# A change to a kernel

A Trainium2 kernel in Tile. Each change is traced through the code before it is run; then its result is given, and at the end why.

## The reference

~~~python
import jax, jax.numpy as jnp
from jax import lax
import numpy as np
D_MODEL = 1024
BATCH = 1
SEQ = 2048
DEPTH = 1
GRID_W = 64
HEAD_DIM = 64
A_HEADS = D_MODEL // (2 * HEAD_DIM)
A_KV_HEADS = A_HEADS // 4
A_WINDOW = 128
A_BLOCK = 128
B_HEADS = D_MODEL // (2 * HEAD_DIM)
B_KH_MAX = 8
B_KW = 16
D_FF = 4 * D_MODEL
EPS = 1e-6
A_WIDTH = A_HEADS * HEAD_DIM
A_KV_WIDTH = A_KV_HEADS * HEAD_DIM
B_WIDTH = B_HEADS * HEAD_DIM
IN_WIDTH = A_WIDTH + 2 * A_KV_WIDTH + 3 * B_WIDTH + 2 * D_MODEL
kernel_name = "hybrid_window_gqa_natten_gated_encoder"
def rms_norm(x, g):
    xf = x.astype(jnp.float32)
    var = jnp.mean(xf * xf, axis=-1, keepdims=True)
    return (xf * lax.rsqrt(var + EPS)).astype(x.dtype) * g
def alibi_slopes(n):
    return 2.0 ** (-8.0 * jnp.arange(1, n + 1, dtype=jnp.float32) / n)
def windowed_gqa(q, k, v, sink):
    b, s, _, d = q.shape
    nb = s // A_BLOCK
    grp = A_HEADS // A_KV_HEADS
    qb = q.reshape(b, nb, A_BLOCK, A_KV_HEADS, grp, d)
    pad = ((0, 0), (A_BLOCK, A_BLOCK), (0, 0), (0, 0))
    kp = jnp.pad(k, pad)
    vp = jnp.pad(v, pad)
    slopes = alibi_slopes(A_HEADS).reshape(A_KV_HEADS, grp)
    sink_f = sink.astype(jnp.float32).reshape(A_KV_HEADS, grp)
    scale = d ** -0.5
    def block(i):
        qi = qb[:, i]
        ki = lax.dynamic_slice_in_dim(kp, i * A_BLOCK, 3 * A_BLOCK, axis=1)
        vi = lax.dynamic_slice_in_dim(vp, i * A_BLOCK, 3 * A_BLOCK, axis=1)
        q_pos = i * A_BLOCK + jnp.arange(A_BLOCK)
        k_pos = (i - 1) * A_BLOCK + jnp.arange(3 * A_BLOCK)
        dist = jnp.abs(q_pos[:, None] - k_pos[None, :])
        valid = (dist <= A_WINDOW) & (k_pos[None, :] >= 0) & (k_pos[None, :] < s)
        sc = jnp.einsum('bqkgd,bskd->bkgqs', qi, ki).astype(jnp.float32) * scale
        sc = sc - slopes[:, :, None, None] * dist.astype(jnp.float32)
        sc = jnp.where(valid, sc, -jnp.inf)
        sink_col = jnp.broadcast_to(sink_f[None, :, :, None, None], sc.shape[:-1] + (1,))
        p = jax.nn.softmax(jnp.concatenate([sc, sink_col], axis=-1), axis=-1)[..., :-1]
        return jnp.einsum('bkgqs,bskd->bqkgd', p.astype(v.dtype), vi)
    out = lax.map(block, jnp.arange(nb))
    return jnp.moveaxis(out, 0, 1).reshape(b, s, A_WIDTH)
def neighborhood_attn(q, k, v, rpb):
    b, s, h, d = q.shape
    rows = s // GRID_W
    kh = min(B_KH_MAX, rows)
    qg = q.reshape(b, rows, GRID_W, h, d)
    kg = k.reshape(b, rows, GRID_W, h, d)
    vg = v.reshape(b, rows, GRID_W, h, d)
    cols = jnp.arange(GRID_W)
    col_start = jnp.clip(cols - B_KW // 2, 0, GRID_W - B_KW)
    col_idx = col_start[:, None] + jnp.arange(B_KW)[None, :]
    dc = col_idx - cols[:, None] + (B_KW - 1)
    rpb_f = rpb.astype(jnp.float32)
    scale = d ** -0.5
    def row(r):
        r0 = jnp.clip(r - kh // 2, 0, rows - kh)
        kr = lax.dynamic_slice_in_dim(kg, r0, kh, axis=1)
        vr = lax.dynamic_slice_in_dim(vg, r0, kh, axis=1)
        kn = kr[:, :, col_idx]
        vn = vr[:, :, col_idx]
        qr = lax.dynamic_index_in_dim(qg, r, axis=1, keepdims=False)
        sc = jnp.einsum('bchd,brckhd->bhcrk', qr, kn).astype(jnp.float32) * scale
        dr = r0 + jnp.arange(kh) - r + (B_KH_MAX - 1)
        bias = rpb_f[:, dr[:, None, None], dc[None, :, :]]
        sc = sc + jnp.transpose(bias, (0, 2, 1, 3))[None]
        p = jax.nn.softmax(sc.reshape(b, h, GRID_W, kh * B_KW), axis=-1)
        p = p.reshape(b, h, GRID_W, kh, B_KW).astype(v.dtype)
        return jnp.einsum('bhcrk,brckhd->bchd', p, vn)
    out = lax.map(row, jnp.arange(rows))
    return jnp.moveaxis(out, 0, 1).reshape(b, s, B_WIDTH)
def setup_inputs(seed: int = 0) -> dict:
    key = jax.random.key(seed)
    ks = jax.random.split(key, 14)
    f32 = jnp.float32
    def nrm(k, shape, scale):
        return jax.random.normal(k, shape, f32) * scale
    return {
        "x": nrm(ks[0], (BATCH, SEQ, D_MODEL), 1.0),
        "norm_mix": 1.0 + nrm(ks[1], (DEPTH, D_MODEL), 0.02),
        "w_in": nrm(ks[2], (DEPTH, D_MODEL, IN_WIDTH), D_MODEL ** -0.5),
        "b_gate": nrm(ks[3], (DEPTH, 2 * D_MODEL), 0.01),
        "sink": nrm(ks[4], (DEPTH, A_HEADS), 0.5),
        "rpb": nrm(ks[5], (DEPTH, B_HEADS, 2 * B_KH_MAX - 1, 2 * B_KW - 1), 0.1),
        "w_proj_a": nrm(ks[6], (DEPTH, A_WIDTH, D_MODEL), A_WIDTH ** -0.5),
        "w_proj_b": nrm(ks[7], (DEPTH, B_WIDTH, D_MODEL), B_WIDTH ** -0.5),
        "w_out": nrm(ks[8], (DEPTH, D_MODEL, D_MODEL), D_MODEL ** -0.5),
        "norm_mlp": 1.0 + nrm(ks[9], (DEPTH, D_MODEL), 0.02),
        "w_up": nrm(ks[10], (DEPTH, D_MODEL, D_FF), D_MODEL ** -0.5),
        "w_down": nrm(ks[11], (DEPTH, D_FF, D_MODEL), D_FF ** -0.5),
        "norm_final": 1.0 + nrm(ks[12], (D_MODEL,), 0.02),
    }
def reference(x, norm_mix, w_in, b_gate, sink, rpb, w_proj_a, w_proj_b, w_out,
              norm_mlp, w_up, w_down, norm_final):
    b, s, _ = x.shape
    sizes = [A_WIDTH, A_KV_WIDTH, A_KV_WIDTH, B_WIDTH, B_WIDTH, B_WIDTH, D_MODEL, D_MODEL]
    offsets = [int(o) for o in np.cumsum(sizes)[:-1]]
    for l in range(DEPTH):
        h = rms_norm(x, norm_mix[l])
        z = h @ w_in[l]
        q_a, k_a, v_a, q_b, k_b, v_b, g_a, g_b = jnp.split(z, offsets, axis=-1)
        y_a = windowed_gqa(q_a.reshape(b, s, A_HEADS, HEAD_DIM),
                           k_a.reshape(b, s, A_KV_HEADS, HEAD_DIM),
                           v_a.reshape(b, s, A_KV_HEADS, HEAD_DIM), sink[l])
        y_b = neighborhood_attn(q_b.reshape(b, s, B_HEADS, HEAD_DIM),
                                k_b.reshape(b, s, B_HEADS, HEAD_DIM),
                                v_b.reshape(b, s, B_HEADS, HEAD_DIM), rpb[l])
        gates = jax.nn.sigmoid((jnp.concatenate([g_a, g_b], axis=-1) + b_gate[l])
                               .astype(jnp.float32)).astype(x.dtype)
        merged = (gates[..., :D_MODEL] * (y_a @ w_proj_a[l])
                  + gates[..., D_MODEL:] * (y_b @ w_proj_b[l]))
        x = x + merged @ w_out[l]
        h2 = rms_norm(x, norm_mlp[l])
        x = x + jnp.square(jax.nn.relu(h2 @ w_up[l])) @ w_down[l]
    return rms_norm(x, norm_final)
_drawn_inputs = setup_inputs
def setup_inputs(seed=0):
    import zlib
    import numpy as np
    out = dict(_drawn_inputs(seed))
    spreads = {}
    factors = {'norm_mix': 8.0,
     'b_gate': 39.19,
     'sink': 8.0,
     'rpb': 6.998,
     'norm_mlp': 9.203,
     'norm_final': 8.252}
    for name, (base, spread) in spreads.items():
        noise = np.random.default_rng([zlib.crc32(name.encode()), seed]).standard_normal(out[name].shape)
        drawn = base * np.exp(spread * noise) if base else spread * noise
        out[name] = __import__('jax').numpy.asarray(drawn.astype(out[name].dtype))
    for name, factor in factors.items():
        out[name] = (out[name] * factor).astype(out[name].dtype)
    return out
~~~

## The kernel

This version passes the check below. Parts that the changes do not touch are left out, as marked.

~~~python
from contextlib import ExitStack, nullcontext
import concourse.bass as bass
import concourse.tile as tile
from concourse import mybir
from concourse.masks import make_identity
from concourse._compat import with_exitstack
F32 = mybir.dt.float32
F32R = mybir.dt.float32r
AF = mybir.ActivationFunctionType
ALU = mybir.AluOpType
PSUM = bass.MemoryType.PSUM
DRAM = bass.MemoryType.DRAM
D = 1024
# ... lines 14 to 16 left out
BH = 8
FF = 4096
EPS = 1e-6
P = 128
KC = D // P
# ... lines 22 to 28 left out
O_QA, O_KA, O_VA, O_QB, O_KB, O_VB, O_GA, O_GB = 0, 512, 640, 768, 1280, 1792, 2304, 3328
# ... lines 30 to 41 left out
    off, at = {}, 0
# ... lines 43 to 58 left out
    at = 0
# ... lines 60 to 76 left out
def encoder_layer(ctx, tc, x, norm_mix, w_in, b_gate, sink, rpb, w_pa, w_pb, w_out,
                  norm_mlp, w_up, w_down, norm_final, dist_a, mask_b, out):
    nc = tc.nc
    V, A, G, PE, SY = nc.vector, nc.scalar, nc.gpsimd, nc.tensor, nc.sync
    def pool(name, side=None, space=None, stack=None):
# ... lines 82 to 86 left out
        return (stack or ctx).enter_context(tc.tile_pool(name=name, bufs=1, **kw))
    def pools(stack, side, tags, name):
        return {t: pool(f"{name}_{t}", side=side, stack=stack) for t in tags}
    cp = pool("cp", side="left")
    cr = pool("cr", side="right")
# ... lines 92 to 94 left out
    def psum(tag, bufs):
        n_ps[0] += 1
        return pps[tag].tile([P, 512], F32, tag=tag, bufs=bufs, name=f"{tag}_{n_ps[0]}")
    n_t = [0]
    def T(pl, shape, dt, tag, bufs):
        n_t[0] += 1
        pl = pl[tag] if isinstance(pl, dict) else pl
        return pl.tile(shape, dt, tag=tag, bufs=bufs, name=f"{tag}_{n_t[0]}")
    ident = cp.tile([P, P], F32, name="ident")
    make_identity(nc, ident)
# ... lines 105 to 112 stand in the diff
    def flipped(t):
        (step, n), _ = t.ap
        return bass.AP(t.tensor, t.offset + P - 1, [[step, n], [P, 4], [-16, 8], [-1, 16]])
    def bcast(ap1d, n):
        return bass.AP(ap1d.tensor, ap1d.offset, [[0, P], [1, n]])
    qs_a = [[dp.tile([P, 4, 8, P], F32, name=f"qs_a{g}{m}") for m in range(2)] for g in range(2)]
    ks_a = [dp.tile([2, P, S // 2], F32, name=f"ks_a{m}") for m in range(2)]
    vs_a = [dp.tile([2, P, 8, P], F32, name=f"vs_a{m}") for m in range(2)]
    qs_b = [dp.tile([2, P, 4, 4, P], F32, name=f"qs_b{t}") for t in range(4)]
    ks_b = [dp.tile([2, P, S], F32, name=f"ks_b{t}") for t in range(4)]
    vs_b = [dp.tile([4 * GW, 4, 512], F32, name=f"vs_b{t}") for t in range(4)]
    h1d = [dp.tile([D, BT], F32, name=f"h1d{b}") for b in range(2)]
    zg = [[dp.tile([2, D, BT], F32, name=f"zg{b}")] for b in range(NB)]
    y_a = [dp.tile([256, S], F32, name=f"y_a{g}") for g in range(2)]
    y_b = [dp.tile([P, S], F32, name=f"y_b{t}") for t in range(4)]
    x2d = [dp.tile([BT, D], F32, name=f"x2d{b}") for b in range(NB)]
    tabs = [dp.tile([BH, T_ROWS * w], F32, name=f"tab{n}") for n, w in enumerate((24, 32, 24))]
# ... lines 130 to 132 left out
    def flush(keep=0, queue=A):
        while len(pending) > keep:
            queue.dma_start(*pending.pop(0))
    def split_weights(raw, hl, eng):
        A.copy(hl[:, 0], raw)
        eng.tensor_tensor(out=hl[:, 1], in0=raw, in1=hl[:, 0].bitcast(F32), op=ALU.subtract)
# ... lines 139 to 142 left out
        at = 0
# ... lines 144 to 147 left out
    def split_slice(raw, eng=None):
        hl = T(wp, [P, 2, KC, P], F32R, "whl", 2)
        split_weights(raw, hl, eng or G)
# ... lines 151 to 153 left out
    def mm3(ps, lh, ll, rh, rl, first, last):
        PE.matmul(ps, lh, rh, start=first, stop=False)
        PE.matmul(ps, lh, rl, start=False, stop=False)
        return PE.matmul(ps, ll, rh, start=False, stop=last).ins
# ... lines 158 to 161 left out
    def feature_steps(ps, hl, pages):
        hi, lo = pages
        for k in range(KC):
            issued[0] = mm3(ps, hl[:, 0, k, :], hl[:, 1, k, :], hi[k // 4][:, k % 4, :], lo[k // 4][:, k % 4, :],
                            k == 0, k == KC - 1)
            if k == 3 and owed:
                owed.pop()()
# ... lines 169 to 171 left out
    def load_tile(pl, tag, bufs, rows):
        t = T(pl, [P, D], F32, tag, bufs)
        last_dma[0] = SY.dma_start(t, rows).ins
        return t
    def rstd_shared(pl, t):
        st = T(pl, [P, 4], F32, "st", 4)
        junk = T(pl, [P, 512], F32, "junk", 1)
        A.activation(junk, t[:, 0:512], AF.Square, accum_out=st[:, 0:1])
        other = T(pl, [P, 512], F32, "junkv", 1)
        V.tensor_tensor_reduce(out=other, in0=t[:, 512:1024], in1=t[:, 512:1024], scale=1.0, scalar=0.0,
                               op0=ALU.mult, op1=ALU.add, accum_out=st[:, 1:2])
        r = st[:, 2 : 3]
        V.scalar_tensor_tensor(out=r, in0=st[:, 0:1], scalar=D * EPS, in1=st[:, 1:2], op0=ALU.add, op1=ALU.add)
        G.tensor_tensor(out=r, in0=r, in1=power, op=ALU.pow)
        return r
    def rstd_of(pl, t, jp=None, mean=False):
        st = T(pl, [P, 4], F32, "st", 4)
        junk = T(pl if jp is None else jp, [P, 512], F32, "junk", 1)
        for n in range(2):
# ... lines 191 to 198 stand in the diff
        for t in tiles:
            if by_scalar:
                A.activation(t, t, AF.Copy, scale=rstd_of(pl, t, jp, True))
            else:
                V.tensor_scalar(t, t, rstd_of(pl, t, jp), float(D) ** 0.5, ALU.mult, ALU.mult)
    def turned_out(d, ht, tiles, g, gain=None, queue=None):
        hv = ht.rearrange("p (j t c) -> p t j c", j=8, t=4)
        for t in range(4):
            V.transpose(out=hv[:, t], in_=tiles[t][:, g * 256 : (g + 1) * 256].rearrange("p (j c) -> p j c", j=8))
# ... lines 208 to 218 left out
        V.transpose(out=t[:, 0:32], in_=t[:, 32:64])
# ... lines 220 to 227 left out
    def add(eng, out, a, b, op=ALU.add):
        return eng.tensor_tensor(out=out, in0=a, in1=b, op=op).ins
    casts, copied = [], [None]
    def split(src, hi, lo, eng):
        casts.append(A.copy(hi, src).ins)
        return eng.tensor_tensor(out=lo, in0=src, in1=hi.bitcast(F32), op=ALU.subtract).ins
# ... lines 234 to 239 left out
    def ring(stack, tag, shape, dt, bufs, side="right"):
        pl = pool(f"r_{tag}", side=side, stack=stack)
        return lambda: T(pl, shape, dt, tag, bufs)
    PAGE = [P, 4, BT]
    xf = x[0]
    s_z = ExitStack()
    s_zp = ExitStack()
# ... lines 247 to 251 left out
    def zbank(pl, bufs=1):
        n_ps[0] += 1
        return pl.tile([P, 512], F32, tag="b", bufs=bufs, name=f"zb_{n_ps[0]}")
    in_page = {n: ring(s_z, f"zh{n}", PAGE, F32R, 2, "left") for n in (1, 2, 6)}
    in_raw = ring(s_z, "zraw", PAGE, F32, 4, "left")
    s_x = ExitStack()
    xp = pools(s_x, "left", ("xin",), "x0")
# ... lines 259 to 265 left out
    s_kv = ExitStack()
    kvw = ring(s_kv, "kvw", [P, 4, 256], F32, 2)
    xp.update(pools(s_kv, "right", ("junk", "junkv", "st"), "x0"))
# ... lines 269 to 271 left out
        def tile(self, *a, **k):
            return zbank(tpool, 2)
    def x_tiles(pl, b, bufs):
        out = []
        for t in range(4):
            xt = T(pl, [P, D], F32, "xin", bufs) if t < bufs else in_v2[0]()
            if b > 1:
                for a in range(4):
                    r = b * BT + a * P + t * 32
                    SY.dma_start(xt[32 * a : 32 * a + 32], xf[r : r + 32])
            else:
                r = b * BT + t * P
                last_dma[0] = SY.dma_start(xt, xf[r : r + P]).ins
            out.append(xt)
# ... lines 286 to 294 left out
    def in_left(ws, w, skip=(), behind=None):
# ... lines 296 to 300 left out
        for n in ORDER:
            if n in skip:
                continue
            with tc.issue_after(behind[0]) if behind else nullcontext():
# ... lines 305 to 307 left out
                elif n == 6:
                    add(V, a21, a11, a21, ALU.subtract)
                    s2 = in_sum()[:, :, 0:w]
                    add(V, s2, a22, a21, ALU.subtract)
                elif n == 3:
                    add(V, a12, a12, s2, ALU.subtract)
            yield parts({1: a11, 2: a12, 5: s1, 6: s2, 7: a21, 4: a22, 3: a12}[n], V)
    def v_parts(col, b, vt, p2, v2):
        for t in range(4):
            issued[0] = PE.transpose(p2[:, t * P : (t + 1) * P], vt[:, t * P : (t + 1) * P], ident).ins
# ... lines 318 to 328 left out
        hi, lo = (vv[(slice(None),) * z + (n,)] for n in range(2))
        A.copy(hi.bitcast(F32R), p2v)
        V.tensor_tensor(out=lo.bitcast(F32R), in0=p2v, in1=hi, op=ALU.subtract)
        return out
    def qk_parts(col, b, src, t2):
        th, tl = t2[:, 0], t2[:, 1]
        if O_QB <= col < O_VB:
# ... lines 336 to 342 left out
            A.copy(hr, pv)
            V.tensor_tensor(out=lr, in0=pv, in1=hv, op=ALU.subtract)
        else:
            scale = 1.0 if col == O_KA else 0.125
            A.activation(th.bitcast(F32R), src, AF.Copy, scale=scale)
            last_low[0] = V.scalar_tensor_tensor(out=tl.bitcast(F32R), in0=src, scalar=scale, in1=th,
                                                 op0=ALU.mult, op1=ALU.subtract).ins
# ... lines 350 to 361 left out
    def in_result(col, b, src, in_psum):
# ... lines 363 to 366 left out
        if in_psum:
            t = in_e()[:, 0] if is_v(col) else in_c()
            A.copy(t, src)
# ... lines 370 to 376 left out
    def in_quad(c, w, lf, right, ybanks=ypool, zbanks=zpool):
# ... lines 378 to 380 left out
        for n in ORDER:
            hl, (rh, rl) = next(lf), right[n]
            for a in range(na):
# ... lines 384 to 394 left out
                if n == 1:
                    c1[a] = in_c()
                    copied[0] = A.copy(c1[a], ps).ins
# ... lines 398 to 414 left out
    def scaled(out, ps, k):
        A.activation(out, ps, AF.Copy, scale=g_mix[:, k : k + 1])
    def scaled_less(out, ps, k, t):
        return V.scalar_tensor_tensor(out=out, in0=ps, scalar=g_mix[:, k : k + 1], in1=t, op0=ALU.mult,
                                      op1=ALU.subtract)
# ... lines 420 to 432 left out
    with tc.issue_after(last_dma[0]), nc.allow_non_contiguous_dma(reason="small per-feature vectors"):
        SY.dma_start(bg[:, 0:16], b_gate[0].rearrange("(k p) -> p k", p=P))
        SY.dma_start(sink_t, bcast(sink[0], AH))
    for t in tiles[0]:
        V.tensor_scalar(t, t, rstd_shared(xp, t), float(D) ** 0.5, ALU.mult, ALU.mult)
    right = {n: (in_page[n](), in_page[n]()) for n in (1, 2)}
    tbanks = [(tpool, 2), (zpool[0], 1), (tpool, 2), (zpool[1], 1), (ypool[0], 1), (ypool[1], 1)]
    for k in range(KC):
        ps = zbank(*tbanks[k % 6])
        turned(ps, tiles[0], k)
        h, l = (t[:, k % 4] for t in right[1 + k // 4])
        scaled(h, ps, k)
        last_low[0] = scaled_less(l, ps, k, h.bitcast(F32)).ins
    sums0, sums1 = [last_low[0]], [None]
    t1, t3 = in_raw(), in_raw()
    quad0 = in_quad(*QUADS[0], in_left(ws0, P, behind=sums0), right, xpool[1:], xpool[:1])
    quad1 = in_quad(*QUADS[1], in_left(ws1, 256, behind=sums1), right)
# ... lines 450 to 452 left out
    for n, t in enumerate(tiles[1]):
        V.tensor_scalar(t, t, rstd_shared(xp, t), float(D) ** 0.5, ALU.mult, ALU.mult)
# ... lines 455 to 457 left out
    def operands2():
        while True:
            yield ops2.pop(0)
    quad2 = in_quad(*QUADS[2], operands2(), right)
    for p in range(2):
        t = T(xp, [P, D], F32, "xin", 8).rearrange("p (k c) -> p k c", k=4)
# ... lines 464 to 466 left out
        if p == 0:
            with tc.issue_after(last_part[0]):
                for o, h, l in zip(halves(t1), *map(halves, right[1])):
                    add(V, o, h.bitcast(F32), l.bitcast(F32))
        next(quad2)
    for n in (5, 3, 6):
        right[n] = (in_page[n](), in_page[n]())
    def page_parts(n, t, eng):
        for s, h, l in zip(halves(t), *map(halves, right[n])):
            split(s, h, l, eng)
    for k in range(KC):
# ... lines 478 to 485 left out
        else:
            h, l = (t[:, kk] for t in right[3])
# ... lines 488 to 493 left out
    for n in (7, 4):
        right[n] = (in_page[n](), in_page[n]())
# ... lines 496 to 498 left out
    for o, h, l in zip(halves(t1), *map(halves, right[2])):
        add(V, o, h.bitcast(F32), o, ALU.subtract)
# ... lines 501 to 511 left out
    s_v = ExitStack()
    in_v2.append(ring(s_v, "zv3", [P, 1024], F32, 2))
    ws = in_weights(*QUADS[2])
    def bias_tables():
        rp = rpb[0]
        for n, (w, lo_rel) in enumerate(((24, -8), (32, -8), (24, -15))):
            tb = in_e()[0:BH].rearrange("h a b -> h (a b)")[:, 0 : T_ROWS * w]
            tb3 = tb.rearrange("h (r w) -> h r w", w=w)
            G.memset(tb, 0.0)
# ... lines 521 to 523 left out
            G.tensor_scalar(tb, tb, 8.0, 1.0, ALU.mult, ALU.mult)
            SY.dma_start(tabs[n], tb)
    for q in range(2, len(QUADS)):
        if q == 5:
            s_v.close()
            in_v2.pop()
            xp = pools(s_z, "right", ("xin", "st"), "x2")
        if q == 7:
            bias_tables()
        del casts[:]
        lf = list(in_left(ws, 256, (1, 2) if q == 2 else ()))
        if q + 1 < len(QUADS):
            ws = in_weights(*QUADS[q + 1])
        if q in (5, 6):
            b = q - 3
            xt = x_tiles(xp, b, 3)
            if q == 5:
                normalised(xp, xt, Junk(), by_scalar=True)
# ... lines 542 to 548 stand in the diff
                turned_out(h1d[b - 2], in_e().rearrange("p k x -> p (k x)"), xt, n - 2)
    s_z.close()
    s_zp.close()
    s_pp = ExitStack()
    pps.update({t: pool(f"pp_{t}", space=PSUM, stack=s_pp) for t in ("mm", "s", "pt", "av", "av1")})
    s_w = ExitStack()
    wp = pools(s_w, "right", ("raw", "whl", "z"), "w")
    s_h = ExitStack()
    hpl = [pool(f"hT{n}", side="left", stack=s_h) for n in range(4)]
    s_a = ExitStack()
    ap_ = pools(s_a, "left", ("ka1", "va1", "qraw", "qa", "sta", "sa", "ya", "ph", "pl", "biasa1", "byhead", "ve"), "a")
    ap_.update(pools(s_a, "right", ("biasa0", "va0", "ka0"), "a"))
    hp = {}
    def h_pages(b):
        hi, lo = [], []
        for p in range(2):
            h, l = (T(hpl[2 * (b - 2) + p], PAGE, F32R, "hT", 2) for _ in range(2))
            for n, (hh, ll) in enumerate(zip(halves(h), halves(l))):
# ... lines 567 to 569 left out
                for k in range(2):
                    gain = g_mix[:, p * 4 + n * 2 + k : p * 4 + n * 2 + k + 1]
                    A.activation(hh[:, k], raw[:, k], AF.Copy, scale=gain)
                    V.scalar_tensor_tensor(out=ll[:, k], in0=raw[:, k], scalar=gain, in1=hh[:, k].bitcast(F32),
                                           op0=ALU.mult, op1=ALU.subtract)
            hi.append(h)
            lo.append(l)
        hp[b] = hi, lo
    h_pages(2)
    def qk_tile(col, scale, tiled=False):
        raw = load_slice([(cols(w_in[0], col), KC)])
        yield
        hl = split_slice(raw, V if col == O_KA else G)
# ... lines 583 to 590 left out
    def v_tile(col):
        raw = load_slice([(cols(w_in[0], col), KC)])
        yield
        hl = split_slice(raw, V if col == O_VA else G)
        yield
        for b in (2, 3):
# ... lines 597 to 599 left out
            A.copy(vt, ps)
# ... lines 601 to 608 left out
    slope, sink_p = head_of[:, 0:2], head_of[:, 2:4]
    for h in range(4):
        at = slice(h * A_Q, (h + 1) * A_Q)
        for g in range(2):
            G.memset(slope[at, g : g + 1], 2.0 ** -(4 * g + h + 1))
        G.tensor_copy(out=sink_p[at], in_=sink_t[at].rearrange("p (g h) -> p g h", g=2)[:, :, h])
    def make_bias_a(g):
        t = T(ap_, [P, A_K], F32, f"biasa{g}", 1)
        SY.dma_start(t, dist_a)
        G.tensor_scalar(t, t, slope[:, g : g + 1], 1.0, ALU.mult, ALU.mult)
# ... lines 619 to 622 left out
    sas = [T(ap_, [P, 4, 384], F32, "sa", 4) for _ in range(4)]
    for t in sas:
        for u in range(4):
            for lo, hi in ((0, u * A_Q), (u * A_Q + A_K, 384)):
                if lo < hi:
                    G.memset(t[:, u, lo:hi], 0.0)
    def load_kv(g, m, behind=None):
        k, kd = kas[g][:, :, m * (S // 2) : (m + 1) * (S // 2)], ks_a[m][g]
        with tc.issue_after(behind) if behind else nullcontext():
            SY.dma_start(k[:, 0].bitcast(F32), kd)
# ... lines 633 to 638 stand in the diff
        def __init__(self, g, i):
            self.g, self.i = g, i
            self.c0, self.c1 = (1 if i == 0 else 0), (2 if i == 15 else 3)
            self.span = [(max(u * A_Q, self.c0 * P), min(u * A_Q + A_K, self.c1 * P)) for u in range(4)]
        def load(self):
            self.by_head = T(ap_, [P, 4, P], F32, "qraw", 3)
            self.s = sas[len(began) % 4]
            began.append(SY.dma_start(self.by_head, qs_a[self.g][self.i // 8][:, :, self.i % 8]).ins)
        def order(self):
# ... lines 648 to 654 stand in the diff
                    with tc.issue_after(shares[2]):
                        make_bias_a(g)
                self.st = T(ap_, [P, 8, 4], F32, "sta", 8)
            mx, nm, sm, es, ri = (self.st[:, k, :] for k in range(5))
            sink_g = sink_p[:, g : g + 1]
            lo, hi = self.span[u]
            n = hi - lo
            base = (self.i - 1) * P
            ps = psum("s", 2)
            with in_turn() if forced else nullcontext():
                for z in range(2):
                    ins = PE.matmul(ps[:, :n], self.q[:, u].rearrange("p h q -> p (h q)"), kas[g][:, z, base + lo : base + hi],
                                    start=z == 0, stop=z == 1).ins
            if forced:
# ... lines 669 to 680 stand in the diff
                share = G.tensor_scalar(s[:, u, lo:hi], s[:, u, lo:hi], ri[:, u : u + 1], 1.0, ALU.mult, ALU.mult)
            shares.append(share.ins)
        def groups(self):
            c0, c1 = self.c0, self.c1
            kinds = ["middle", "outer"]
            if c0 == 0 or c1 == 3:
                kinds.append("rest")
            return kinds
        def rows(self):
            self.ve = T(ap_, [P, 2, P], F32R, "ve", 2)
            for c in (0, 2):
                if self.c0 <= c < self.c1:
                    rows = vas[self.g][64 - 32 * c : 128 - 32 * c, self.i - 1 + c]
                    for half in (slice(0, 64), slice(64, P)):
                        G.tensor_copy(out=self.ve[half, c // 2], in_=rows)
        def turn(self, kind):
            pt = psum("pt", 2)
            s, v = self.s, vas[self.g]
            ph = T(ap_, [P, 512], F32R, "ph", 2)
            with in_turn():
                if kind == "rest":
                    cs = [c for c in (2, 0) if self.c0 <= c < self.c1]
                    at = slice(0 if 2 in cs else 256, 512 if 0 in cs else 256)
                    for c in cs:
                        for u in (0, 1) if c == 2 else (2, 3):
                            k = 2 * P if c == 2 else 64
                            ins = PE.transpose(pt[0:64, u * P : (u + 1) * P], s[:, u, k : k + 64], ident).ins
                else:
                    keys = [(u, 1 if kind == "middle" else u // 2 * 2) for u in range(4)]
                    keys = [(u, c) for u, c in keys if self.c0 <= c < self.c1]
                    at = slice(keys[0][0] * P, (keys[-1][0] + 1) * P)
                    for u, c in keys:
# ... lines 713 to 725 stand in the diff
                cs = slice(us[0] * P, (us[-1] + 1) * P)
                todo.extend((v[:, self.i - 1 + c], t[:, cs], cs) for t in (ph, pl))
            return todo
        def product(self, kind, todo):
            g, i = self.g, self.i
            if kind == "middle":
                self.po = psum("av1" if i % 2 else "av", 1)
            po = self.po
            end = self.groups()[-1] == kind
            with in_turn():
                for n, (rows, p, at) in enumerate(todo):
                    ins = PE.matmul(po[:, at], rows, p, start=kind == "middle" and n == 0, stop=end and n == len(todo) - 1,
                                    skip_group_check=True).ins
            issued[0] = ins
# ... lines 740 to 744 left out
            A.copy(t4, by_u[64:128])
# ... lines 746 to 749 left out
    def chain(gens):
        for k, g in enumerate(gens):
# ... lines 752 to 756 left out
    def gate_tile(f, blocks):
# ... lines 758 to 761 left out
        for b in blocks:
# ... lines 763 to 765 left out
            A.copy(z, ps)
# ... lines 767 to 783 left out
    units = [Unit(g, i) for g in (1, 0) for i in range(7)] + [Unit(g, i) for g in range(2) for i in range(7, 16)]
    AHEAD, PLAIN, SCORE, STEP = 3, 24 * KC, 0.27, 0.68
    FIRST = {(0, 2): 16, (1, 0): 17, (1, 2): 18, (2, 0): 20, (2, 2): 22, (3, 0): 24}
    def prepare(n):
        if n + 2 < len(units):
            units[n + 2].load()
        if n + 1 < len(units):
            units[n + 1].order()
    given = 0
    def plain(upto):
        nonlocal given
        while given < upto:
            with in_turn():
                next(fill)
            given += 1
    units[0].load()
    units[1].load()
    units[0].order()
    for n in range(AHEAD):
        prepare(n)
        for u in range(4):
            if (n, u) in FIRST:
                plain(FIRST[n, u])
# ... lines 807 to 813 stand in the diff
        if c == "middle":
            x.rows()
            if n == 9:
                flush(queue=SY)
                for g in range(2):
                    load_kv(g, 1, began[8 + 3 * g])
# ... lines 820 to 829 stand in the diff
            y.product(*z)
    y, *z = behind.pop(0)
    y.product(*z)
# ... lines 833 to 839 stand in the diff
    yb = T(bp, [P, BT], F32, "yb", 1)
    masks = T(bp, [P, btotal], F32, "masks", 1)
    with tc.issue_after(began[20]):
        SY.dma_start(masks, mask_b)
    jstart = {0: bstart[0], 1: bstart[2], 2: bstart[4]}
    def make_bias_b(h, jt):
        j = (0, 1, 3)[jt]
        w = B_W[j]
        t = T(bp, [P, 1280 if jt == 1 else 1024], F32, "biasl" if jt == 1 else f"biass{n_short[0] % 2}", 1)[:, : 40 * w]
        n_short[0] += jt != 1
        raw = T(bp, [P, 512], F32, f"braw{(n_raw[0] + 1) % 2 if n_raw[0] > 1 else 0}", 1)[:, : 16 * w]
# ... lines 851 to 853 left out
        with tc.issue_after(began[20]):
            SY.dma_start(raw, src)
        for i in (0, 1, 3):
# ... lines 857 to 859 left out
            out, mask, rows = t[:, o : o + n], masks[:, jstart[jt] + o : jstart[jt] + o + n], raw[:, at : at + n]
            G.tensor_tensor(out=out.rearrange("p (q x r) -> p q x r", x=w, r=4),
# ... lines 862 to 864 left out
    def load_k(h):
        k = T(bp, [P, 2, S], F32R, f"kb{h % 2}", 1)
# ... lines 867 to 871 left out
    class Near:
# ... lines 873 to 875 left out
        def load(self, bias):
            self.k, self.bias = kbs[self.h], bias if self.j == 2 else make_bias_b(self.h, self.jt)
            self.q = T(bp, [P, 4, P], F32R, f"qb{self.n % 3}", 1)
            SY.dma_start(self.q.bitcast(F32), qs_b[self.h // 2][self.h % 2][:, :, self.j])
            return self.bias
        def load_v(self):
            w, e = self.w, self.h % 2
            self.v = T(bp, [P, 8, P], F32R, f"vb{self.n % 3}", 1)
            SY.dma_start(self.v[: 4 * w].rearrange("p (b c) d -> p b (c d)", b=4).bitcast(F32),
                         vs_b[self.h // 2][4 * B_C0[self.j] : 4 * (B_C0[self.j] + w), :, e * 256 : e * 256 + 256])
        def score(self, i, forced=True):
            w, j = self.w, self.j
            if i == 0:
                self.st, self.s = T(bp, [P, 4, 4], F32, "stb", 8), []
            mx, nm, sm, ri = (self.st[:, n, :] for n in range(4))
            kv = self.k.rearrange("p z (q f) -> p z q f", q=8)
            s = self.s
            n = B_NR[i] * w
            ps = psum("s", 2)
            with in_turn() if forced else nullcontext():
                for z in range(2):
                    ins = PE.matmul(ps[:, :n], self.q[:, i, :],
                                    kv[:, z, B_R0[i] // 4 : (B_R0[i] + B_NR[i]) // 4, 4 * B_C0[j] : 4 * (B_C0[j] + w)],
                                    start=z == 0, stop=z == 1).ins
            if forced:
                issued[0] = ins
            o = boff[(self.jt, IT[i])]
            si = T(bp, [P, 512], F32, f"sb{self.n % 3}", 4)
            V.tensor_tensor_reduce(out=si[:, :n], in0=ps[:, :n], in1=self.bias[:, o : o + n], scale=1.0, scalar=-3.0e38,
                                   op0=ALU.add, op1=ALU.max, accum_out=mx[:, i : i + 1])
            s.append(si)
            if i < 3:
                return
            A.activation(nm, mx, AF.Copy, scale=-0.125)
            for i in range(4):
                n = B_NR[i] * w
                last_exp[0] = A.activation(s[i][:, :n], s[i][:, :n], AF.Exp, bias=nm[:, i : i + 1], scale=0.125,
                                           accum_out=sm[:, i : i + 1]).ins
            V.reciprocal(ri, sm)
            for i in range(4):
                n = B_NR[i] * w
                G.tensor_scalar(s[i][:, :n], s[i][:, :n], ri[:, i : i + 1], 1.0, ALU.mult, ALU.mult)
        def turn(self, pair):
            w, kp = self.w, 4 * self.w
            pt = psum("pt", 2)
            at, pieces = 0, []
            with in_turn():
                for c in (2 * pair, 2 * pair + 1):
                    i0, ni = B_USE[c]
                    for i in range(i0, i0 + ni):
                        rr = (4 * c - B_R0[i]) * w
                        ins = PE.transpose(pt[:kp, at + (i - i0) * P : at + (i - i0 + 1) * P], self.s[i][:, rr : rr + kp],
                                           ident).ins
                    pieces.append((c, i0, ni, at))
                    at += ni * P
            issued[0] = ins
            ph = T(bp, [P, 512], F32R, "phb", 3)
            pl = T(bp, [P, 512], F32R, "plb", 3)
            last_parts[0] = (A.copy(ph[:kp, :at], pt[:kp, :at]).ins,
                             V.tensor_tensor(out=pl[:kp, :at], in0=pt[:kp, :at], in1=ph[:kp, :at].bitcast(F32),
                                             op=ALU.subtract).ins)
            return ph, pl, pieces
        def product(self, pair, ph, pl, pieces):
# ... lines 939 to 943 left out
            with in_turn():
                for x, (c, i0, ni, o) in enumerate(pieces):
                    for z, src in enumerate((ph, pl)):
                        ins = PE.matmul(po[:, i0 * P : (i0 + ni) * P], self.v[:kp, c, :], src[:kp, o : o + ni * P],
                                        start=pair == x == z == 0, stop=(c == 7 and z == 1), skip_group_check=True).ins
            issued[0] = ins
# ... lines 950 to 954 left out
            A.copy(y, po[64 - at : 128 - at, :])
# ... lines 956 to 958 left out
    units = [Near(4 * h + n, h, j) for h in range(BH) for n, j in enumerate((0, 3, 1, 2) if h == 0 else range(4))]
    kbs, bias = {0: load_k(0)}, None
    for n in range(2):
        bias = units[n].load(bias)
    for n in range(2):
        units[n].load_v()
        for i in range(4):
            units[n].score(i, False)
        if n == 0:
            kbs[1] = load_k(1)
            bias = units[2].load(bias)
    pairs = [(n, p) for n in range(len(units)) for p in range(4)]
    scored, begin, SCORE, last_plain = 0, given, 0.4, 41 * KC
    whole = (last_plain + PLAIN - given) * STEP + 4 * (len(units) - 2) * SCORE
    for at, (n, p) in enumerate(pairs):
        x = units[n]
        if p == 0:
            if n % 4 == 2 and n + 6 < len(units):
                kbs[(n + 6) // 4] = load_k((n + 6) // 4)
            if n + 3 < len(units):
                bias = units[n + 3].load(bias)
        if p == 1 and n + 2 < len(units):
            units[n + 2].load_v()
        behind.append((x, p, *x.turn(p)))
        if n + 2 < len(units):
            for i in ((p,) if n else ((), (), (0, 1), (2, 3))[p]):
                units[n + 2].score(i)
                scored += 1
        plain(begin + round(((at + 1) / len(pairs) * whole - scored * SCORE) / STEP))
        if len(behind) > 1:
            y, *z = behind.pop(0)
            y.product(*z)
    y, *z = behind.pop(0)
# ... lines 992 to 994 left out
    s_b.close()
    s_pg = ExitStack()
    p4 = pools(s_pg, "right", ("page", "yraw", "z", "ht"), "m")
    def load_y(b):
        yh, yl = [], []
        for n in range(2):
            h = T(p4, [P, 4, BT], F32R, "page", 4)
            l = T(p4, [P, 4, BT], F32R, "page", 4)
            for c in range(4):
                raw = T(p4, [P, BT], F32, "yraw", 6)
                src = (y_a[c // 2][(c % 2) * P : (c % 2 + 1) * P] if n == 0 else y_b[c])[:, b * BT : (b + 1) * BT]
                last_dma[0] = SY.dma_start(raw, src).ins
# ... lines 1007 to 1010 left out
                with ExitStack() as behind:
                    if b == 0:
                        for ins in last_parts[0]:
                            behind.enter_context(tc.issue_after(ins))
                    A.copy(hc, raw)
                    V.tensor_tensor(out=lc, in0=raw, in1=hc.bitcast(F32), op=ALU.subtract)
# ... lines 1017 to 1024 left out
    h2d = [dp.tile([D, BT], F32, name=f"h2d{b}") for b in range(NB)]
    s_wo = ExitStack()
    pwo = pool("pwo", side="left", stack=s_wo)
    p4x = pools(s_wo, "left", ("gt", "xr", "mh", "ml"), "m")
    p4x["st"] = cp
# ... lines 1030 to 1034 left out
        def tile(self, *a, **k):
            return psum("av", 1)
    wo, n_gate = [], [0]
    def load_wo(n):
        rv = T(p4x, [P, D], F32, "xr", 5)
        SY.dma_start(rv, w_out[0][n * P : (n + 1) * P, :])
        hl = T(pwo, [P, 2, D], F32R, "wo", 8)
        A.copy(hl[:, 0], rv)
        V.tensor_tensor(out=hl[:, 1], in0=rv, in1=hl[:, 0].bitcast(F32), op=ALU.subtract)
        wo.append(hl)
    def x2_tiles(pl, tag, bufs, b):
        return [load_tile(pl, tag, bufs, x2d[b][t * P : (t + 1) * P]) for t in range(4)]
# ... lines 1047 to 1052 left out
    s_up = ExitStack()
# ... lines 1054 to 1075 left out
    def up_left(ws, behind=None):
# ... lines 1077 to 1083 left out
        with tc.issue_after(behind) if behind else nullcontext():
            out[1] = parts(a11, V)
        s1 = up_rings["S"]()
        with tc.issue_after(behind) if behind else nullcontext():
            add(V, s1, a21, a22)
        out[5] = parts(s1, V)
        add(V, a21, a11, a21, ALU.subtract)
        s2 = up_rings["S"]()
        add(V, s2, a22, a21, ALU.subtract)
# ... lines 1093 to 1096 left out
        add(V, a12, a12, s2, ALU.subtract)
# ... lines 1098 to 1102 left out
    def parts_ahead(n):
        src = h2d[2] if n == 1 else h2s_d[n]
        for k in range(4):
            lo, hi = up_rings["chunk"](), up_rings["chunk"]()
            with tc.issue_after(stored[0]) if k == 0 and stored[0] else nullcontext():
                SY.dma_start(lo, src[k * P : (k + 1) * P, :])
            yield
            A.copy(hi.bitcast(F32R), lo)
            V.tensor_tensor(out=lo.bitcast(F32R), in0=lo, in1=hi, op=ALU.subtract)
            for z, t in enumerate((hi, lo)):
                SY.dma_start(h2p_d[n][z][k * P : (k + 1) * P, :], t)
    def with_gain(t, k):
        A.activation(t, t, AF.Copy, scale=g_mlp[:, k : k + 1])
    def ahead(k):
        b = {}
        for j, p in ((0, 0), (1, 0), (1, 1), (0, 1)):
            b[p, j] = up_rings["chunk"]()
            with tc.issue_after(stored[0]):
                SY.dma_start(b[p, j], h2d[2 + j][p * BT + k * P : p * BT + (k + 1) * P, :])
        t1, t3, t2, t4 = b[0, 0], b[0, 1], b[1, 1], b[1, 0]
        for n, out, x, y in ((5, t1, t3, t1), (7, t3, t2, t3), (6, t2, t2, t1), (4, t4, t4, t2)):
# ... lines 1124 to 1127 left out
            add(V, out, x, y, ALU.subtract)
            SY.dma_start(h2s_d[n][k * P : (k + 1) * P, :], out)
    page_done = [None]
    def up_right(m):
        right = {}
# ... lines 1133 to 1135 left out
        def parts(n, src):
            hi, lo = up_page[n](), up_page[n]()
            for s, h, l in zip(halves(src), halves(hi), halves(lo)):
                last = split(s, h, l, V)
            right[n] = (hi, lo)
            page_done[0] = last
        def less(out, a, c):
            for o, x, y in zip(halves(out), halves(a), halves(c)):
                add(V, o, x, y, ALU.subtract)
# ... lines 1145 to 1148 left out
        def loaded(n):
            right[n] = up_page[n](), up_page[n]()
            for t, d in zip(right[n], h2p_d[n]):
                SY.dma_start(t.bitcast(F32), d.rearrange("(k p) t -> p k t", p=P))
        if m:
# ... lines 1154 to 1157 left out
            yield right
# ... lines 1159 to 1179 left out
        yield right
# ... lines 1181 to 1192 left out
    def up_quad(m, q, lf, right, spread):
# ... lines 1194 to 1197 left out
        def keep(n, a, c):
            stored[0] = SY.dma_start(ats[n][2 * q + a][:, m], c).ins
        for n in (1, 5, 6, 2, 7, 4, 3):
            hl, (rh, rl) = lf[n], right[n]
            last = None
            for a in range(2):
# ... lines 1204 to 1213 left out
                if n == 1:
                    c1[a] = up_rings["c"]()
                    A.copy(by_token(c1[a]), by_place(ps))
# ... lines 1217 to 1233 left out
                elif n == 3:
# ... lines 1235 to 1239 left out
                    add(V, a21, a11, a21, ALU.subtract)
                    keep(7, a, a21)
                    add(V, a11, a22, a11, ALU.subtract)
                    keep(6, a, a11)
                    add(V, a12, a12, a11, ALU.subtract)
                    keep(3, a, a12)
            if last:
                with tc.issue_after(last):
# ... lines 1248 to 1268 left out
    for b in range(NB):
# ... lines 1270 to 1273 left out
        def gated(f, n):
# ... lines 1275 to 1283 left out
            g = loaded_gates.pop((b, f, n))
            with tc.issue_after(last_exp[0]):
                A.activation(g, g, AF.Sigmoid, bias=bg[:, 8 * n + f : 8 * n + f + 1])
# ... lines 1287 to 1291 left out
        for f in range(8):
# ... lines 1293 to 1297 left out
            both = gates[f, 0]
            V.tensor_tensor(out=both, in0=both, in1=gates[f, 1], op=ALU.add)
            A.copy(mh[:, f], both)
            V.tensor_tensor(out=ml[:, f], in0=both, in1=mh[:, f].bitcast(F32), op=ALU.subtract)
            if b == 0:
                with tc.issue_after(first_load):
# ... lines 1304 to 1309 left out
        for t in range(4):
            row0 = b * BT + t * P
            xt = load_tile(p4x, "xr", 5, xf[row0 : row0 + P])
# ... lines 1313 to 1316 left out
            for c in range(2):
                xc = xt[:, c * BT : (c + 1) * BT]
                ps = psum("pt", 2)
# ... lines 1320 to 1324 left out
            put(x2d[b][t * P : (t + 1) * P], xt)
            tiles.append(xt)
# ... lines 1327 to 1336 left out
    for m in range(2):
        right = next(rights)
# ... lines 1339 to 1342 left out
        for q in range(8):
# ... lines 1344 to 1353 left out
            up_quad(m, q, lf, right, spread)
    s_up.close()
    s_dn = ctx.enter_context(ExitStack())
# ... lines 1357 to 1365 left out
    st_ = ring(s_dn, "st", [P, 4], F32, 16)
    gf = ring(s_dn, "gf", [P, D], F32, 1)()
    rows = [ring(s_dn, tag, [P, BT], F32, 8) for tag in "XYZW"]
    X, Y, Z, W = ([r() for _ in range(8)] for r in rows)
    SY.dma_start(gf, bcast(norm_final, D))
    G.tensor_scalar(gf, gf, float(D) ** 0.5, 1.0, ALU.mult, ALU.mult)
# ... lines 1372 to 1383 left out
    def make_t2(k):
        b11, b12, b22 = w_block(k, 0, 0), w_block(k, 0, 1), w_block(k, 1, 1)
        t2[k] = t2_()
        add(V, b12, b22, b12, ALU.subtract)
        add(V, t2[k], b12, b11)
    def right_raw(n, k):
# ... lines 1390 to 1395 left out
        add(V, t, *((t2[k], w) if n == 7 else (w, t2[k])), ALU.subtract)
# ... lines 1397 to 1403 left out
    def add_x2(c, i, j, t):
        r = row_of(i, t)
        xt = x2_()
        SY.dma_start(xt, x2d[r // BT][r % BT : r % BT + P, j * BT : (j + 1) * BT])
        add(V, c, c, xt)
    sums = {}
    def squares(c, i, j, t):
# ... lines 1411 to 1413 left out
        return A.activation(junk, c, AF.Square, accum_out=sums[i, t][:, j : j + 1]).ins
    def finish(c, i, t, src=None):
        st = sums[i, t]
        r = st[:, 2 : 3]
        V.scalar_tensor_tensor(out=r, in0=st[:, 0:1], scalar=D * EPS, in1=st[:, 1:2], op0=ALU.add, op1=ALU.add)
        G.tensor_tensor(out=r, in0=r, in1=power, op=ALU.pow)
        o = out[0, row_of(i, t) : row_of(i, t) + P]
        late, early = 1 - i, i
        V.scalar_tensor_tensor(out=c[late], in0=src or c[late], scalar=r, in1=gf[:, late * BT : (late + 1) * BT],
                               op0=ALU.mult, op1=ALU.mult)
# ... lines 1424 to 1435 left out
    later, waiting = [], []
    def evict(n, t, ps):
# ... lines 1438 to 1459 left out
        else:
# ... lines 1461 to 1464 left out
            if waiting:
                with tc.issue_after(square):
                    waiting.pop()()
# ... lines 1468 to 1530 left out
~~~

## The check

Each version is built for the chip and then run in the instruction-level simulator with its race detector on. The run must end, and the outputs must be finite and agree with the reference within bounds. A version can fail by a data race, a semaphore race, a deadlock, NaN or inf, wrong values, a read of memory that it has not written, or a refusal by the build. The simulator fills memory that was never written with NaN and refuses most reads of bytes that still belong to an earlier tile. Tile gives a tile its slot at its first write; tiles of one tag take their slots in the order in which the code first writes them, while other ready work may be reordered; a deadlock over slots is found when the kernel is built.

## Change 1, to the kernel above

~~~diff
--- before.py
+++ after.py
@@ -105,8 +105,10 @@
     g_mix = cp.tile([P, KC], F32, name="g_mix")
     bg = cp.tile([P, 24], F32, name="bg")
     sink_t = cp.tile([P, AH], F32, name="sink_t")
-    power = cr.tile([P, 1], F32, name="power")
+    half = cr.tile([P, 2], F32, name="power")
+    power, eps = half[:, 0:1], half[:, 1:2]
     G.memset(power, -0.5)
+    G.memset(eps, EPS)
     warm = cp.tile([P, 1], F32, name="warm")
     G.memset(warm, 1.0)
     A.activation(warm, warm, AF.Square)
@@ -191,8 +193,11 @@
             A.activation(junk, t[:, n * 512 : (n + 1) * 512], AF.Square, scale=float(D) ** -0.5 if mean else 1.0,
                          accum_out=st[:, n : n + 1])
         r = st[:, 2 : 3]
-        V.scalar_tensor_tensor(out=r, in0=st[:, 0:1], scalar=EPS if mean else D * EPS, in1=st[:, 1:2],
-                               op0=ALU.add, op1=ALU.add)
+        if mean:
+            G.tensor_tensor(out=r, in0=st[:, 0:1], in1=st[:, 1:2], op=ALU.add)
+            G.tensor_tensor(out=r, in0=r, in1=eps, op=ALU.add)
+        else:
+            V.scalar_tensor_tensor(out=r, in0=st[:, 0:1], scalar=D * EPS, in1=st[:, 1:2], op0=ALU.add, op1=ALU.add)
         G.tensor_tensor(out=r, in0=r, in1=power, op=ALU.pow)
         return r
     def normalised(pl, tiles, jp=None, by_scalar=False):
@@ -542,7 +547,7 @@
         ops2.extend(lf if q == 2 else ())
         for n, _ in enumerate(quad2 if q == 2 else in_quad(*QUADS[q], iter(lf), right)):
             if q == 6 and n == 0:
-                for t, behind in zip(xt, 2 * [copied[0]] + 2 * [casts[4]]):
+                for t, behind in zip(xt, 2 * [copied[0]] + 2 * [casts[5]]):
                     with tc.issue_after(behind):
                         normalised(xp, [t], Junk(), by_scalar=True)
             if q in (5, 6) and 2 <= n < 6:
@@ -633,6 +638,12 @@
             SY.dma_start(k[0:64, 1].bitcast(F32), kd[64:128])
             SY.dma_start(k[64:128, 1].bitcast(F32), kd[0:64])
             SY.dma_start(vas[g][:, 8 * m : 8 * m + 8].bitcast(F32), vs_a[m][g])
+    cast, low = [None], [None]
+    def behind_parts():
+        both = ExitStack()
+        for ins in (cast[0], low[0]):
+            both.enter_context(tc.issue_after(ins))
+        return both
     def in_turn():
         return tc.issue_after(issued[0]) if issued[0] else nullcontext()
     class Unit:
@@ -648,7 +659,7 @@
             self.q = T(ap_, [P, 4, 4, A_Q], F32R, "qa", 2)
             G.tensor_copy(out=self.q.rearrange("p u h q -> p h u q"),
                           in_=self.by_head.rearrange("p h (u q) -> p h u q", u=4))
-        def score(self, u, forced=True):
+        def score(self, u, forced=True, later=False):
             g, s = self.g, self.s
             if u == 0:
                 if bias_a[g] is None:
@@ -669,12 +680,21 @@
                 issued[0] = ins
             V.tensor_tensor_reduce(out=s[:, u, lo:hi], in0=ps[:, :n], in1=bias_a[g][:, lo - u * A_Q : hi - u * A_Q],
                                    scale=1.0, scalar=sink_g, op0=ALU.add, op1=ALU.max, accum_out=mx[:, u : u + 1])
-            if u < 3:
+            if u == 3 and not later:
+                self.weigh((0, 1))
+                self.weigh((2, 3))
+        def weigh(self, us):
+            s = self.s
+            mx, nm, sm, es, ri = (self.st[:, k, :] for k in range(5))
+            sink_g = sink_p[:, self.g : self.g + 1]
+            if us[0] == 0:
+                A.activation(nm, mx, AF.Copy, scale=-1.0)
+                A.activation(es, mx, AF.Exp, bias=sink_g, scale=-1.0)
+            for u in us:
+                lo, hi = self.span[u]
+                A.activation(s[:, u, lo:hi], s[:, u, lo:hi], AF.Exp, bias=nm[:, u : u + 1], accum_out=sm[:, u : u + 1])
+            if us[0] == 0:
                 return
-            A.activation(nm, mx, AF.Copy, scale=-1.0)
-            A.activation(es, mx, AF.Exp, bias=sink_g, scale=-1.0)
-            for u, (lo, hi) in enumerate(self.span):
-                A.activation(s[:, u, lo:hi], s[:, u, lo:hi], AF.Exp, bias=nm[:, u : u + 1], accum_out=sm[:, u : u + 1])
             V.tensor_tensor(out=sm, in0=sm, in1=es, op=ALU.add)
             V.reciprocal(ri, sm)
             for u, (lo, hi) in enumerate(self.span):
@@ -713,13 +733,13 @@
                         ins = PE.transpose(pt[:, u * P : (u + 1) * P], s[:, u, c * P : (c + 1) * P], ident).ins
             issued[0] = ins
             if kind == "rest":
-                A.copy(ph[0:64, at], pt[0:64, at])
-                V.tensor_tensor(out=ph[64:P, at], in0=pt[0:64, at], in1=ph[0:64, at].bitcast(F32), op=ALU.subtract)
+                cast[0] = A.copy(ph[0:64, at], pt[0:64, at]).ins
+                low[0] = V.tensor_tensor(out=ph[64:P, at], in0=pt[0:64, at], in1=ph[0:64, at].bitcast(F32), op=ALU.subtract).ins
                 ats = {c: slice(0, 256) if c == 2 else slice(256, 512) for c in cs}
                 return [(self.ve[:, c // 2], ph[:, ats[c]], ats[c]) for c in cs]
             pl = T(ap_, [P, 512], F32R, "pl", 2)
-            A.copy(ph[:, at], pt[:, at])
-            V.tensor_tensor(out=pl[:, at], in0=pt[:, at], in1=ph[:, at].bitcast(F32), op=ALU.subtract)
+            cast[0] = A.copy(ph[:, at], pt[:, at]).ins
+            low[0] = V.tensor_tensor(out=pl[:, at], in0=pt[:, at], in1=ph[:, at].bitcast(F32), op=ALU.subtract).ins
             todo = []
             for c in sorted({c for _, c in keys}):
                 us = [u for u, cc in keys if cc == c]
@@ -807,7 +827,7 @@
             units[n].score(u, (n, u) >= (0, 2))
     plain(FIRST[AHEAD, 0])
     chunks = [(n, c) for n, x in enumerate(units) for c in x.groups()]
-    behind, scored, begin = [], 0, given
+    behind, weighed, scored, begin = [], [], 0, given
     whole = (PLAIN - given) * STEP + 4 * (len(units) - AHEAD) * SCORE
     for at, (n, c) in enumerate(chunks):
         x = units[n]
@@ -820,10 +840,16 @@
             if n + AHEAD < len(units):
                 prepare(n + AHEAD)
         behind.append((x, c, x.turn(c)))
+        if weighed:
+            with behind_parts():
+                y, us = weighed.pop(0)
+                y.weigh(us)
         if n + AHEAD < len(units):
             for u in {"middle": (0, 1), "outer": (2, 3), "rest": ()}[c]:
-                units[n + AHEAD].score(u)
+                units[n + AHEAD].score(u, later=True)
                 scored += 1
+                if u == 3:
+                    weighed = [(units[n + AHEAD], us) for us in ((0, 1), (2, 3))]
         plain(begin + round(((at + 1) / len(chunks) * whole - scored * SCORE) / STEP))
         if len(behind) > 1:
             y, *z = behind.pop(0)
@@ -833,7 +859,7 @@
     flush(queue=SY)
     s_a.close()
     s_b = ExitStack()
-    bp = pools(s_b, "right", ("masks", "kb0", "qb0", "braw0", "biass0", "stb", "biass1", "qb1", "qb2", "braw1", "biasl", "kb1"), "b")
+    bp = pools(s_b, "right", ("masks", "kb0", "qb0", "braw0", "biass0", "stb", "qb1", "qb2", "biass1", "braw1", "biasl", "kb1"), "b")
     bp.update(pools(s_b, "left", ("sb0", "sb1", "sb2", "vb0", "vb1", "vb2", "phb", "plb", "yb"), "b"))
     boff, bstart, btotal = bias_layout()
     last_exp, last_parts, n_raw, n_short = [None], [None], [0], [0]
~~~

### Trace

1. Hunks in order.
 - (a) Tile `power` [P,1] in `cr` becomes `half` [P,2]. Views `power` and `eps` are cut from it, and there is a second `G.memset`.
 - (b) `rstd_of` with `mean=True`: one VectorE op becomes two GpSimd adds on column 2 of an `st` tile.
 - (c) `casts[4]` becomes `casts[5]` as the anchor for tiles 2 and 3 at q=6.
 - (d) New `cast`, `low` and `behind_parts`.
 - (e) `Unit.score` gains `later`; its tail moves to `weigh(us)`. Touches `sta` tiles and `sas`.
 - (f) `turn` records its copy and its subtract.
 - (g) The main loop calls `score(u, later=True)` and drains `weighed`.
 - (h) In the `bp` pool list, `biass1` moves behind `qb2`.

2. Hunk (a): who writes `eps`? `G.memset(eps, EPS)` does, before any later read. `power` keeps its own memset of -0.5. Every printed use of `power` is `in1=power` with a [P,1] partner, and `half[:, 0:1]` is [P,1]. The tile grows by 4 bytes per partition and stays within the padding to 32 bytes, so a space sum is not needed. The loop variable `half` in `rows` is local to that method, so it does not disturb the views.

3. Hunk (b): is the arithmetic the same? The old form was `(st0 + EPS) + st1`; the new one is `(st0 + st1) + eps`. With `scale=D**-0.5` inside Square, the two sums add up to the mean, so EPS is the right constant. Then comes `op=ALU.pow` with -0.5, as before. Are the operands legal for GpSimd? `st` is in SBUF, in a pool opened without `space`, and `eps` is in `cr`, also SBUF. The `Junk()` PSUM tile is touched only by ScalarE. The Trainium skill warns that consecutive GpSimd instructions are no barrier between the cores. Here, though, the second add and the pow read column 2 in the same partitions that their predecessor wrote, so each core reads its own 16 partitions. Tile also tracks the read after write on `st`. The `else` branch keeps `D * EPS`, which belongs to the unscaled squares.

4. Hunk (c): does index 5 exist? `del casts[:]` runs at each q, then `lf = list(in_left(ws, 256, ()))` for q=6 yields once per n in `ORDER`. Seven parts are named in the dictionary `{1,2,5,6,7,4,3}`. The body of `parts` is left out, and how many times it calls `split` is not shown. One call each gives indices 0 to 6, so 5 is in range.

5. Can the edge to `casts[5]` close a cycle? The edge runs from the ScalarE instructions of `normalised` to a cast traced earlier. That cast may wait for a slot freed by matmuls of the same quad that are traced later, as `casts[4]` could. A cycle would need those matmuls to wait for `turned_out` of `xt`, whose first `in_e()` comes at n=2. The ring size of the parts and the yield points of `in_quad` are left out, so this cannot be fully closed. The move is one part later, and the matmuls that free the next slot belong to an early part. No printed line makes those depend on `xt`.

6. Hunk (e), the first three units. `units[n].score(u, (n, u) >= (0, 2))` leaves `later` False, so at u=3 it runs `weigh((0,1))` then `weigh((2,3))`. In `weigh`, `self.st` was set by `score` at u=0. Column groups 0 to 4 are unpacked under the same names. `nm` and `es` are built for all four columns when `us[0] == 0`, and all four `mx` columns are written by then. The exponentials of u=0 and 1 fill `sm[:,0:2]`, and the second call fills `sm[:,2:4]`. Only after that does `V.tensor_tensor(out=sm, in0=sm, in1=es)` run, so no column of `sm` is read unwritten. The result equals the removed loop.

7. Do the names left in `score` still resolve? `mx` and `sink_g` are set before the reduce. `ri`, `s` and `self.span` are used in `weigh`, which defines or reaches all three. `share` and `shares.append(share.ins)` now sit in `weigh`. `shares[2]` is read when `bias_a[g]` is None. For the g=0 switch that is unit 7, scored in chunk n=4, and by then units 0, 1 and 2 have each appended one share. How `bias_a[1]` is made for the first unit is in left-out lines that the change does not touch.

8. Hunk (g), first trips. n=0, i=0: `c1` is 3, so the groups are middle, outer, rest.
 - Middle: `weighed` is empty; scores unit 3 u=0,1.
 - Outer: scores u=2,3 and sets `weighed` to two entries for unit 3.
 - Rest: pops (0,1).
 - n=1 middle: pops (2,3), and scores unit 4 u=0,1.

 A middle trip without rest, n=10: middle pops (0,1) of unit 12. Outer pops (2,3) of unit 12, then scores unit 13 u=2,3 and refills. Does the assignment `weighed = [...]` ever discard an entry? At least two chunks lie between two refills, and each pops one before the score lines, so it is empty when overwritten.

9. Last trips. There are 14 + 18 = 32 units; n=28 scores unit 31 and refills at its outer chunk. n=29 has i=13, so two groups: middle and outer drain both. Unit 31 turns at n=31, after its shares are traced. In general unit n+3 is fully weighed by n+1, two units before its transposes. `sas[(n+3)%4]` last belonged to unit n-1, whose turns are all traced by chunk n. `sta` has 8 slots, and each tile lives for about two units.

10. Hunk (d): is either anchor ever None? `behind_parts` runs only with `weighed` filled, after at least three `turn` calls, and each branch of `turn` sets both `cast[0]` and `low[0]`. The ScalarE work of `weigh` goes behind the current copy and the VectorE work behind the current subtract. Do these close a cycle? The copy needs the transposes and a `ph` slot. That slot is freed by the product of two chunks before, traced at the end of the previous chunk. The transposes read `s` of unit n, while `weigh` writes `s` of a unit ahead, in another of the four buffers. All edges point to earlier work, so none loops back. The GpSimd shares get no edge, but Tile still orders them after `reciprocal` through `ri`.

11. Hunk (h): same twelve tags, reordered, so the total does not change. Addresses over the closed `s_a` pools shift. Reuse of that space waits for the old tiles' releases, which come from instructions traced before `s_a.close()`. Nothing traced there depends on a `bp` tile. The tags looked up (`qb{n%3}`, `biass{..%2}`, `braw0/1`) all remain present.

12. Weighing. No printed line yields a fault. The riskiest new access is `sm` and `nm` split over two `weigh` calls while `weighed` is refilled. It is closed by `if us[0] == 0: return` together with the two pops before each refill. What remains open is the slot interplay of `casts[5]`, a possible deadlock at build that rests on left-out lines. The forecast is that this version passes.

Verdict before the run: it passes the check (chance of passing: 83 in 100).

### Result

The version passed the check. It also gave the right result on a Trainium2 chip.

## Why change 1 passed

A near version produced NaN or inf:

~~~text
NonfiniteError: dt.float32@xr_1372_11371_set:[[1024, 128], [1, 512]]_acted has 63488 nonfinite elements, 96.875%
~~~

From that version to this one:

~~~diff
--- before.py
+++ after.py
@@ -660,5 +660,5 @@
             G.tensor_copy(out=self.q.rearrange("p u h q -> p h u q"),
                           in_=self.by_head.rearrange("p h (u q) -> p h u q", u=4))
-        def score(self, u, forced=True):
+        def score(self, u, forced=True, later=False):
             g, s = self.g, self.s
             if u == 0:
@@ -681,5 +681,5 @@
             V.tensor_tensor_reduce(out=s[:, u, lo:hi], in0=ps[:, :n], in1=bias_a[g][:, lo - u * A_Q : hi - u * A_Q],
                                    scale=1.0, scalar=sink_g, op0=ALU.add, op1=ALU.max, accum_out=mx[:, u : u + 1])
-            if u == 3 and not forced:
+            if u == 3 and not later:
                 self.weigh((0, 1))
                 self.weigh((2, 3))
@@ -847,5 +847,5 @@
         if n + AHEAD < len(units):
             for u in {"middle": (0, 1), "outer": (2, 3), "rest": ()}[c]:
-                units[n + AHEAD].score(u)
+                units[n + AHEAD].score(u, later=True)
                 scored += 1
                 if u == 3:
~~~

`score` no longer does the weighing itself. The three opening units never enter `weighed`, so it could most easily break there. `if u == 3 and not later:` keeps it right: the opening loop passes only `(n, u) >= (0, 2)`, so `later` stays False and both `weigh` calls run at u=3. The main loop passes `later=True` and hands units 3 to 31 to `weighed`, which three chunks per unit drain in two pops.

The near version tests `not forced`. At u=3 the opening expression is `(n, 3) >= (0, 2)`, True for n = 0, 1 and 2, and the main loop's `score(u)` also defaults to True. So no call from `score` ever weighs. Units 3 to 31 still do through `weighed`; units 0, 1 and 2 never get exponentials or shares, and `turn` transposes their raw biased scores.

The message reports 96.875% nonfinite (63488 of 65536) in a 512-column half of an `xr` tile, in the later x2 stage; the ending `_acted` points to a ScalarE activation, but the message does not say which instruction wrote the tile. Likely the masked entries of the raw scores are huge and overflow in that activation; the values of `dist_a` and the lines of `product`'s tail are not printed, and the message names no score tile or unit. The link to units 0, 1 and 2 comes from the code.

The trace in hindsight. The forecast was right. Step 6 decided it: "leaves `later` False, so at u=3 it runs `weigh((0,1))`".

Step 8, "A middle trip without rest, n=10", is false: `c0 == 0 or c1 == 3` holds for every i from 0 to 15, so each unit has three groups. At n=10 middle pops (2,3) of unit 12; (0,1) went at n=9's rest, and outer pops nothing. Step 9, "n=29 has i=13, so two groups", is false likewise: three; n=28's rest and n=29's middle drain the last two. The conclusions stand.

Steps 4 and 5 rested on the left-out `parts` and rings; the pass settles the doubt over `casts[5]`, and the chip result agrees.

To carry over. When a tail moves out of a shared method into a queue, check each caller's flags at the trigger trip, and that the opening units outside the queue still reach the tail.
